# A change to a kernel

A Trainium2 kernel in raw Bass. Each change is traced through the code before it is run; then its result is given, and at the end why.

## The inputs

From the reference program:

~~~python
D_MODEL = 1024
BATCH = 1
SEQ = 256
DEPTH = 1
A_HEADS = 8
A_HEAD_DIM = 64
IDX_HEADS = 8
IDX_DIM = 32
TOPK_MAX = 256
Q_BLOCK = 128
REL_BUCKETS = 32
REL_MAX_DIST = 128
B_HEADS = 4
B_KEY_DIM = 128
B_VAL_DIM = 128
CHUNK = 64
N_EXPERTS = 32
TOP_K = 4
D_FF = 1024
SWIGLU_LIMIT = 7.0
SWIGLU_ALPHA = 1.702
EXPERT_BLOCK = 256
EPS = 1e-6
A_WIDTH = A_HEADS * A_HEAD_DIM
B_WIDTH = B_HEADS * B_VAL_DIM
IN_SPLITS = (A_WIDTH, A_WIDTH, A_WIDTH,
             IDX_HEADS * IDX_DIM, IDX_HEADS, IDX_DIM,
             B_HEADS * B_KEY_DIM, B_HEADS * B_KEY_DIM,
             B_WIDTH, B_WIDTH,
             D_MODEL, D_MODEL)
IN_WIDTH = sum(IN_SPLITS)
kernel_name = "hybrid_dsa_hgrn2_moe_block"
_drawn_inputs = setup_inputs
def setup_inputs(seed: int = 0) -> dict:
    key = jax.random.key(seed)
    ks = jax.random.split(key, 18)
    nrm = jax.random.normal
    f32 = jnp.float32
    return {
        "x": nrm(ks[0], (BATCH, SEQ, D_MODEL), f32),
        "w_in": nrm(ks[1], (DEPTH, D_MODEL, IN_WIDTH), f32) * D_MODEL ** -0.5,
        "w_up_a": nrm(ks[2], (DEPTH, A_WIDTH, D_MODEL), f32) * A_WIDTH ** -0.5,
        "w_up_b": nrm(ks[3], (DEPTH, B_WIDTH, D_MODEL), f32) * B_WIDTH ** -0.5,
        "w_out": nrm(ks[4], (DEPTH, D_MODEL, D_MODEL), f32) * D_MODEL ** -0.5,
        "norm_mix": 1.0 + 0.1 * nrm(ks[5], (DEPTH, D_MODEL), f32),
        "norm_ffn": 1.0 + 0.1 * nrm(ks[6], (DEPTH, D_MODEL), f32),
        "norm_final": 1.0 + 0.1 * nrm(ks[7], (D_MODEL,), f32),
        "hgrn_norm": 1.0 + 0.1 * nrm(ks[8], (DEPTH, B_HEADS, B_VAL_DIM), f32),
        "lb_logits": 0.5 * nrm(ks[9], (DEPTH + 1, B_HEADS * B_KEY_DIM), f32),
        "rel_bias": 0.5 * nrm(ks[10], (REL_BUCKETS, A_HEADS), f32),
        "w_router": nrm(ks[11], (DEPTH, D_MODEL, N_EXPERTS), f32) * D_MODEL ** -0.5,
        "b_router": 0.01 * nrm(ks[12], (DEPTH, N_EXPERTS), f32),
        "w_gu": nrm(ks[13], (DEPTH, N_EXPERTS, D_MODEL, 2 * D_FF), f32) * D_MODEL ** -0.5,
        "b_gu": 0.01 * nrm(ks[14], (DEPTH, N_EXPERTS, 2 * D_FF), f32),
        "w_down": nrm(ks[15], (DEPTH, N_EXPERTS, D_FF, D_MODEL), f32) * D_FF ** -0.5,
        "b_down": 0.01 * nrm(ks[16], (DEPTH, N_EXPERTS, D_MODEL), f32),
    }
def setup_inputs(seed=0):
    import zlib
    import numpy as np
    out = dict(_drawn_inputs(seed))
    spreads = {}
    factors = {'b_gu': 8.0, 'b_down': 8.0}
    for name, (base, spread) in spreads.items():
        noise = np.random.default_rng([zlib.crc32(name.encode()), seed]).standard_normal(out[name].shape)
        drawn = base * np.exp(spread * noise) if base else spread * noise
        out[name] = __import__('jax').numpy.asarray(drawn.astype(out[name].dtype))
    for name, factor in factors.items():
        out[name] = (out[name] * factor).astype(out[name].dtype)
    return out
~~~

## The kernel

This version passes the check below. Parts that the changes do not touch are left out, as marked.

~~~python
import math
from contextlib import ExitStack
import numpy as np
import concourse.bass as bass
from concourse import mybir
F32 = mybir.dt.float32
F32R = mybir.dt.float32r
I32 = mybir.dt.int32
U32 = mybir.dt.uint32
ALU = mybir.AluOpType
ACT = mybir.ActivationFunctionType
AX = mybir.AxisListType
P = 128
D, S = 1024, 256
NT = S // P
NJ = D // P
AH, AD = 8, 64
IH, ID = 8, 32
TOPK = min(256, S // 4)
BH, BD = 4, 128
NE, TOP_K, FF = 32, 4, 1024
BUCKETS, MAX_DIST = 32, 128
EPS = 1e-6
LIMIT, ALPHA = 7.0, 1.702
SLOTS = 64
MAX_ITEMS = NE + S * TOP_K // SLOTS
TAB = 64
NONCAUSAL = -3.0e38
TAKEN = -3.3e38
DROPPED = -1.0e30
PITCH = S + P - 1
SHIFTS = 32
IN_COLS = {"iq": 1536, "aq": 0, "ak": 512, "av": 1024, "bq": 1832, "bf": 2344, "bi": 2856,
           "bg": 3368, "ga0": 3880, "ga1": 4392, "gb0": 4904, "gb1": 5416}
ORDER = ["iq", "aq", "ak", "av", "bq", "bf", "bi", "bg", "ga0", "ga1", "gb0", "gb1"]
IDX_W = IH * ID + IH + ID
RING = 6
SLOTS_IN_RING = 7
CHUNK = 4096
HALF = CHUNK // 2
N_PRE = len(ORDER) + 4
RAW = 3
# ... lines 43 to 48 stand in the diff
    if chunk < SPLIT:
        return chunk % RAW
    if chunk < OUT0:
        return chunk % 2
    return RAW - 1 if chunk == OUT0 else RING - 1
def turn_of(chunk):
    return sum(slot_of(n) == slot_of(chunk) for n in range(SPLIT) if n <= chunk)
def half_turn(chunk):
    return (chunk - SPLIT) // 2 + 1
def parts_before(chunk):
# ... lines 59 to 66 stand in the diff
    if dist < exact:
        return max(dist, 0)
    return min(exact + int(math.log(dist / exact) / math.log(MAX_DIST / exact) * (BUCKETS - exact)),
               BUCKETS - 1)
def shape_constants():
    i = np.arange(P)
    cols = np.full((P, 1), -0.5, np.float32)
    consts = np.concatenate([
        np.eye(P), i[:, None] < i[None, :], np.ones((P, P)),
        np.where(i[None, :] <= i[:, None], 0.0, NONCAUSAL),
        np.broadcast_to(np.arange(S + SLOTS), (P, S + SLOTS)), cols,
        i[:, None] % NE == np.arange(NE)[None, :]], axis=1).astype(np.float32)
    levels = np.zeros((P, LEVELS, P // 2), np.int32)
    for l in range(LEVELS):
        size = 1 << l
        odd = i[(i // size) % 2 == 1]
        levels[:, l, :] = ((i[:, None] // (2 * size) == odd[None, :] // (2 * size))
                           & ((i[:, None] // size) % 2 == 0))
    onehot = np.zeros((BUCKETS, PITCH + 1), np.float32)
    for c in range(PITCH):
        onehot[t5_bucket(S - 1 - c), c] = 1.0
    return consts, levels.reshape(P, LEVELS * P // 2), onehot
def build(nc, x, w_in, w_up_a, w_up_b, w_out, norm_mix, norm_ffn, norm_final, hgrn_norm, lb_logits,
          rel_bias, w_router, b_router, w_gu, b_gu, w_down, b_down, consts, levels, onehot, out):
    ctx = ExitStack()
    with ctx:
        def sb(name, words, dt=F32, parts=P):
            return ctx.enter_context(nc.sbuf_tensor(name, [parts, words], dt))
        def sem(name):
            return ctx.enter_context(nc.semaphore(name))
        with ExitStack() as views:
            def rounded(name, words):
                return views.enter_context(nc.sbuf_tensor(name, [P, words], F32R))
            slot_r = [rounded(f"slot_r{s}", CHUNK) for s in range(SLOTS_IN_RING)]
            x_r, hT_r, hg_r, qk_r, idx_r, work_r = (rounded(name, words) for name, words in (
                ("x_r", NT * D), ("hT_r", NJ * S), ("hg_r", 4096), ("qk_r", CHUNK), ("idx_r", 1536),
# ... lines 103 to 108 stand in the diff
        hg = sb("hg", 4096)
        qk_silu = sb("qk_silu", CHUNK)
        idx_region = sb("idx_region", 1536)
        work = sb("work", NT * D)
        work0 = sb("work0", AH * P)
        va_region = sb("va_region", NT * 512)
        score = sb("score", S + P)
        sig_ab = sb("sig_ab", CHUNK)
        bias_vb = sb("bias_vb", CHUNK)
        cst = sb("cst", 4 * P + S + SLOTS + 1 + NE)
        lvl = sb("lvl", LEVELS * P // 2, I32)
        tiny = sb("tiny", 488)
        itiny = sb("itiny", 8 * NT, U32)
        qk_region, silu_g = qk_silu[:, 0:3072], qk_silu[:, 3072:CHUNK]
# ... lines 123 to 128 stand in the diff
        rel_rows = nc.dram_tensor("rel_rows", (AH, SHIFTS, PITCH + 1), F32)
        def banks(a, b):
            return psum[:, a:b, :].rearrange("p b n -> p (b n)")
        ident, before, ones, noncausal = (cst[:, i * P:(i + 1) * P] for i in range(4))
        iota = cst[:, 4 * P:4 * P + S + SLOTS]
        minus_half = cst[:, 4 * P + S + SLOTS:4 * P + S + SLOTS + 1]
        expert_ident = cst[:, 4 * P + S + SLOTS + 1:4 * P + S + SLOTS + 1 + NE]
        xr = x_sb[:, :].rearrange("p (r d) -> p r d", r=NT)
        hT = hg[:, 0:2048].rearrange("p (j t) -> p j t", j=NJ)
        hT_high = hT_r[:, :].rearrange("p (j t) -> p j t", j=NJ)
        hT_low = x_r[:, :].rearrange("p (j t) -> p j t", j=NJ)
        x_high, x_low, ident_r = x_r[:, :], work_r[:, :], idx_r[:, 1024:1024 + P]
        merged_high, merged_low = hT_high, hT_low
        h2T = hT_region[:, :].rearrange("p (j t) -> p j t", j=NJ)
        perm = work[:, :].rearrange("p (r j q) -> p r j q", r=NT, j=NJ)
        relu1 = work[:, :].rearrange("p (h s) -> p h s", h=AH)
        relu0 = work0[:, :].rearrange("p (h s) -> p h s", h=AH)
        probs = {0: relu0, 1: relu1}
        qT = qk_region[:, 0:1024].rearrange("p (m t) -> p m t", m=4)
        kT = qk_region[:, 1024:2048].rearrange("p (m t) -> p m t", m=4)
        mixT = qk_region[:, 0:1024].rearrange("p (g t) -> p g t", t=P)
        crossT = qk_region[:, 1024:1536].rearrange("p (h t) -> p h t", h=BH)
        y_a_high, y_a_low = qk_r[:, 2048:3072], idx_r[:, 0:1024]
# ... lines 152 to 159 left out
        bias1 = bias_region[:, 0:2048].rearrange("p (h s) -> p h s", h=AH)
        bias0 = bias_region[:, 2048:3072].rearrange("p (h s) -> p h s", h=AH)
        pT0 = bias_region[:, 0:2048].rearrange("p (h q) -> p h q", h=AH)
        pT1 = bias_region[:, 2048:3072].rearrange("p (h q) -> p h q", h=AH)
        bias_gu, bias_dn = va_region[:, :], x_sb[:, FF:FF + 512]
        oh_dist = hprod[0:BUCKETS, 0:PITCH + 1]
        rel_sb = hprod[0:BUCKETS, 512:512 + AH]
        rel_row = hprod[0:AH, 576:576 + PITCH + 1]
# ... lines 168 to 171 left out
        xg_sb, final_gain = x_sb[:, 0:512], work0[:, 0:D]
# ... lines 173 to 188 left out
        row_max, den = {r: take(AH) for r in range(NT)}, {r: take(AH) for r in range(NT)}
# ... lines 190 to 192 left out
        r_top = take(NT * 8).rearrange("p (r k) -> p r k", r=NT)
        r_idx = take(NT * 8).rearrange("p (r k) -> p r k", r=NT)
        r_neg, r_den = take(NT), take(NT)
        r_gate = take(NT * TOP_K).rearrange("p (r k) -> p r k", r=NT)
        sel_pad = take((NT + 1) * NE)
        sel = sel_pad[:, 0:NT * NE].rearrange("p (r e) -> p r e", r=NT)
        gates = take(NT * NE).rearrange("p (r e) -> p r e", r=NT)
        pos = take(NT * NE).rearrange("p (r e) -> p r e", r=NT)
        n_over, cum, le = score[:, S:S + NE], score[:, S + NE:S + 2 * NE], score[:, S + 2 * NE:S + 4 * NE]
        odd_steps, half_over = le[0:1, 0:MAX_ITEMS // 2 - NE // 2], le[0:1, NE - 1:NE]
        g_ffn = take(NJ)
        over = MAX_ITEMS - NE + 1
        over_le = work0[0:1, 256:256 + over * NE].rearrange("p (k e) -> p k e", k=over)
        over_e, over_before, over_none = (le[0:1, i * over:(i + 1) * over] for i in range(3))
        choice = work0[:, 0:256].rearrange("p (r k e) -> p r k e", r=NT, k=TOP_K)
        choice_g = work0[:, 256:512].rearrange("p (r k e) -> p r k e", r=NT, k=TOP_K)
        merge_b = work0[:, 0:512]
        x_in = [sem("x_in0"), sem("x_in1")]
        consts_in, gain_in, params_in, rel_in, cell_zero = (
            sem("consts_in"), sem("gain_in"), sem("params_in"), sem("rel_in"), sem("cell_zero"))
        rel_stored, bias_in = sem("rel_stored"), sem("bias_in")
        w_loaded = [sem(f"w_loaded{s}") for s in range(SLOTS_IN_RING)]
        w_used = [sem(f"w_used{s}") for s in range(SLOTS_IN_RING)]
# ... lines 216 to 223 stand in the diff
        xn_ready, xT_done, hT_ready = sem("xn_ready"), sem("xT_done"), sem("hT_ready")
        hT_high_ready, hT_low_ready, x_back = sem("hT_high_ready"), sem("hT_low_ready"), sem("x_back")
        x_parts_ready = sem("x_parts_ready")
        high_ready, low_ready = sem("high_ready"), sem("low_ready")
        y_a_low_ready, y_b_high_ready, y_b_low_ready = (
            sem("y_a_low_ready"), sem("y_b_high_ready"), sem("y_b_low_ready"))
        evacuated = [sem("evacuated0"), sem("evacuated1")]
        rel_done, rel_row_ready = sem("rel_done"), sem("rel_row_ready")
        sig_ready = sem("sig_ready")
        score_mm, relu_ready, masks_ready, bias_ready = (
            sem("score_mm"), sem("relu_ready"), sem("masks_ready"), sem("bias_ready"))
        logits_mm, logits_ready, max_ready, exp_ready, probs_ready = (
            sem("logits_mm"), sem("logits_ready"), sem("max_ready"), sem("exp_ready"), sem("probs_ready"))
        probsT_mm, probsT_ready, ya_mm, ya_ready = (
            sem("probsT_mm"), sem("probsT_ready"), sem("ya_mm"), sem("ya_ready"))
        lb_shifted, lb_exp, dve_step = sem("lb_shifted"), sem("lb_exp"), sem("dve_step")
        hgrn_ready, diag_mm, level_ready, level_mm, mix_ready = (
            sem("hgrn_ready"), sem("diag_mm"), sem("level_ready"), sem("level_mm"), sem("mix_ready"))
        o_mm, o_squared, o_squares, o_rs_ready, o_normed, yb_mm, yb_ready = (
            sem(n) for n in ("o_mm", "o_squared", "o_squares", "o_rs_ready", "o_normed",
                             "yb_mm", "yb_ready"))
        up_a_mm, up_a_ready = sem("up_a_mm"), sem("up_a_ready")
        merge_mm, merge_ready, out_mm = sem("merge_mm"), sem("merge_ready"), sem("out_mm")
        merged_high_ready, merged_low_ready = sem("merged_high_ready"), sem("merged_low_ready")
        ffn_gain_in, gu_bias_in, down_bias_in, final_gain_in = (
            sem(n) for n in ("ffn_gain_in", "gu_bias_in", "down_bias_in", "final_gain_in"))
        h2T_ready, h2T_ready_act = sem("h2T_ready"), sem("h2T_ready_act")
        h2_ready, h2T_mm, router_mm, router_max, router_exp, sel_ready, pos_mm = (
            sem(n) for n in ("h2_ready", "h2T_mm", "router_mm", "router_max",
                             "router_exp", "sel_ready", "pos_mm"))
        table_ready, last_trip_ready = sem("table_ready"), sem("last_trip_ready")
        h2_ready_act, wr_ready, pick0_ready = sem("h2_ready_act"), sem("wr_ready"), sem("pick0_ready")
        xg_mm, xg_rows_ready, gates_ready, gatesT_mm, gatesT_ready = (
            sem(n) for n in ("xg_mm", "xg_rows_ready", "gates_ready", "gatesT_mm", "gatesT_ready"))
        pick_ready, comb_ready, gate_ready, act_ready = (
            sem(n) for n in ("pick_ready", "comb_ready", "gate_ready", "act_ready"))
        sigm_ready, xg_ready, actT_ready, combT_ready, y_ready = (
            sem(n) for n in ("sigm_ready", "xg_ready", "actT_ready", "combT_ready", "y_ready"))
# ... lines 262 to 268 stand in the diff
        out_ready_act, gained = sem("out_ready_act"), sem("gained")
        w_in_v = w_in[0].rearrange("(p j) n -> p j n", j=NJ)
        up_v = [w[0].rearrange("(m p) n -> p m n", p=P) for w in (w_up_a, w_up_b)]
        out_v = w_out[0].rearrange("(m p) n -> p m n", p=P)
        gu_v = w_gu[0].rearrange("e (p j) n -> e p j n", j=NJ)
        down_v = w_down[0].rearrange("e (p m) n -> e p m n", m=NJ)
        def slot_in(n):
            w = IDX_W if n == 0 else 512
            return ring[:, slot_of(n), 0:NJ * w].rearrange("p (j n) -> p j n", j=NJ)
        def split_parts(n, form):
# ... lines 279 to 285 stand in the diff
        def slot4(s):
            return homes[s].rearrange("p (m n) -> p m n", m=4)
        def slot_gu(p, c, b, half):
            return homes[GU_HOME[p][c]].rearrange("p (j b m h q) -> p j b h m q", j=2, b=2, h=2, q=4)[:, :, b, half]
        block = ctx.enter_context(nc.Block())
        @block.sync
        def _(sp):
            for r in range(NT):
                sp.dma_start(xr[:, r, :], x[0, r * P:(r + 1) * P, :]).then_inc(x_in[r], 16)
            for n in range(SPLIT):
                s = slot_of(n)
                if n == 1:
                    for dst, src in [
                        (tiny_lb, lb_logits), (g_hgrn, hgrn_norm), (lvl[:, :], levels),
                        (router_b, b_router.partition_broadcast(P).rearrange("p a e -> p (a e)")),
                    ]:
                        sp.dma_start(dst, src).then_inc(params_in, 16)
                if n == 2:
                    sp.wait_ge(rel_row_ready, 1)
                    sp.dma_start(rel_rows.ap(), rel_row.unsqueeze(1).broadcast_to([AH, SHIFTS, PITCH + 1])).then_inc(
                        rel_stored, 16)
                if n == RAW + 1:
                    sp.wait_ge(rel_stored, 16)
                    for r, dst in ((1, bias1), (0, bias0)):
                        keys = (r + 1) * P
                        for a in range(0, P, SHIFTS):
                            src = bass.AP(rel_rows, S - 1 - r * P - a,
                                          [[PITCH, SHIFTS], [SHIFTS * (PITCH + 1), AH], [1, keys]])
                            sp.dma_start(dst[a:a + SHIFTS], src).then_inc(bias_in, 16)
# ... lines 315 to 323 stand in the diff
            for n in range(SPLIT, OUT0):
                s = slot_of(n)
                for half in range(2):
                    if n < SPLIT + 2:
                        sp.wait_ge(w_used[s], turn_of(n))
                    else:
                        sp.wait_ge(half_used[s][half], half_turn(n) - 1)
                    if n < len(ORDER):
                        c0, j0 = IN_COLS[ORDER[n]], 4 * half
                        sp.dma_start(slot_in(n)[:, j0:j0 + 4, :], w_in_v[:, j0:j0 + 4, c0:c0 + 512]).then_inc(
                            half_loaded[s][half], 16)
                    else:
                        m0 = 2 * half
                        sp.dma_start(slot4(s)[:, m0:m0 + 2, :], up_v[n - UP_A][:, m0:m0 + 2, :]).then_inc(
                            half_loaded[s][half], 16)
                if n == SPLIT + 1:
                    for c in range(2):
# ... lines 341 to 375 stand in the diff
            def reload_down1(e, p, used):
                sp.wait_ge(y_mm, used + 1)
                load_down(e, p, 1)
            with sp.Fori(0, FREE // 2) as t:
                for p in range(2):
                    reload_gu(t * 2 + (p + 2), p, t + 1)
                    reload_down0(t * 2 + (p + 2), p, t * 2 + (p + 1))
# ... lines 383 to 391 stand in the diff
            last_trip = sp.value_load(table[0:1, 2 * TAB:2 * TAB + 1], min_val=NE // 2 - 1, max_val=MAX_ITEMS // 2 - 1)
            with sp.Fori(AHEAD // 2 + 1, last_trip) as t:
                for p in range(2):
                    e = sp.value_load(table[0:1, bass.ds(t * 2 + p, 1)], min_val=0, max_val=NE - 1)
                    reload_gu(e, p, t)
                    reload_down0(e, p, t * 2 + (p - 1))
                    reload_down1(e, p, t * 2 + p)
            t = last_trip
            downs_before = sp.value_load(table[0:1, 2 * TAB + 1:2 * TAB + 2], min_val=NE - 3, max_val=MAX_ITEMS - 3)
            e = sp.value_load(table[0:1, bass.ds(t * 2, 1)], min_val=0, max_val=NE - 1)
            reload_gu(e, 0, t)
# ... lines 403 to 410 stand in the diff
            reload_down0(e, 1, t * 2)
            sp.wait_ge(y_mm, t * 2 + 2)
            for k in range(2):
                src = down_v[bass.ds(e, 1), :, 4 + 2 * k:6 + 2 * k, :].rearrange("e p m n -> (e p) m n")
                sp.dma_start(slot4(DOWN_HOME[1][1])[:, 2 * k:2 * k + 2, :], src).then_inc(last_down_loaded[k], 16)
            for r in range(NT):
                sp.wait_ge(out_ready, r + 1)
                sp.dma_start(out[0, r * P:(r + 1) * P, 0:512], out_sb[:, r, 0:512]).then_inc(out_stored, 16)
            sp.wait_ge(out_stored, 32 * NT)
        @block.tensor
        def _(pe):
            mm = nc.tensor.matmul
            def transposes(src, bank0, done):
                for r in range(NT):
                    if r:
                        keep_warm(4, 7)
                    pe.wait_ge(*src(r))
                    dst = banks(bank0 + 2 * r, bank0 + 2 * r + 2).rearrange("p (j t) -> p j t", j=NJ)
                    for j in range(NJ):
                        last = nc.tensor.transpose(dst[:, j, :], perm[:, r, j, :], ident)
                    last.then_inc(done, 1)
            def low_part(n, half=0):
# ... lines 433 to 492 left out
            def project(n, half):
# ... lines 494 to 497 left out
                if n < SPLIT:
                    last = half_tok(n, half) if ORDER[n] == "av" else half_T(n, half)
                    if half:
                        last.then_inc(w_used[slot_of(n)], 1)
                else:
                    last = rows_tok(n, half) if ORDER[n] == "bi" else rows_T(n, half)
                    last.then_inc(half_used[slot_of(n)][half], 1)
# ... lines 505 to 510 left out
            mm(psum[0:AH, 7, 0:PITCH + 1], rel_sb, oh_dist, start=True, stop=True).then_inc(rel_done, 1)
            pe.wait_ge(hT_ready, NT)
            pe.wait_ge(w_loaded[slot_of(0)], 16)
# ... lines 514 to 524 left out
            last.then_inc(w_used[slot_of(0)], 1)
# ... lines 526 to 541 left out
            def probs_T(rnd):
                dst = banks(4, 6).rearrange("p (g q) -> p g q", q=P)
                for g in range(8):
                    src = probs[0][:, g, :] if rnd == 2 else \
                        probs[1][:, 4 * rnd + g // 2, (g % 2) * P:(g % 2 + 1) * P]
                    last = nc.tensor.transpose(dst[:, g, :], src, ident)
                last.then_inc(probsT_mm, 1)
            def values():
                dst = banks(4, 6).rearrange("p (m q) -> p m q", m=4)
                for h in range(AH):
# ... lines 552 to 668 left out
            last.then_inc(half_used[slot_of(UP_A)][1], 1)
            pe.wait_ge(y_b_high_ready, 1)
            pe.wait_ge(y_b_low_ready, 1)
            pe.wait_ge(high_ready, parts_before(UP_B) + 2)
            low_part(UP_B, 1)
            halves = [(r, half) for r in range(NT) for half in range(2)]
            def residual():
                pe.wait_ge(x_parts_ready, 3)
                for r, half in halves:
                    cols = slice(r * D + half * 512, r * D + (half + 1) * 512)
# ... lines 679 to 683 left out
            for m in range(NJ):
# ... lines 685 to 688 left out
                last = up(UP_B, m, y_b_high, y_b_low)
# ... lines 690 to 727 left out
            last.then_inc(w_used[slot_of(OUT0)], 1)
# ... lines 729 to 771 left out
            def gate_up(i, p, c, jj, b):
                j = 2 * c + jj
                a = ((j % 4) * 2 + j // 4) * SLOTS
                for half in range(2):
                    last = mm(psum[half * 64:half * 64 + 64, b, :], xgT_sb[:, a:a + SLOTS],
                              slot_gu(p, c, b, half)[:, jj], start=(j == 0), stop=(j == NJ - 1),
# ... lines 778 to 782 left out
                    for half in range(2):
                        rows = slice((2 * b + half) * NE, (2 * b + half + 1) * NE)
                        mm(psum[half * 64:half * 64 + 64, b, :], which_expert[rows, :],
                           bias_gu[rows, :].rearrange("p (m h q) -> p h m q", h=2, q=4)[:, half],
                           start=False, stop=False, skip_group_check=True)
            def act_T(i):
                pe.wait_ge(act_ready, i + 1)
                for c in range(4):
                    last = nc.tensor.transpose(psum[:, 2, c * P:(c + 1) * P], act_sb[:, c * P:(c + 1) * P], ident)
                last.then_inc(actT_mm, 1)
            def comb_T():
                for r in range(NT):
                    tr = nc.tensor.transpose(psum[:, 0, r * P:(r + 1) * P], comb[:, r, :], ident)
                tr.then_inc(combT_mm, 1)
            def down(p, m):
                a = (m % 4) * P + (m // 4) * SLOTS
                for half in range(2):
                    last = mm(psum[half * 64:half * 64 + 64, 2, :], actT_sb[:, a:a + SLOTS],
                              slot4(DOWN_HOME[p][m // 4])[:, m % 4, half * 512:(half + 1) * 512], start=(m == 0),
                              stop=(m == NJ - 1), skip_group_check=True)
                return last
            def item(t, p):
# ... lines 805 to 817 stand in the diff
                for r, half in halves:
                    combine(r, half)
                pe.wait_ge(pick_ready, i + 2)
                gather(0)
                act_T(i)
                gather(1)
                comb_T()
                pe.wait_ge(actT_ready, i + 1)
                pe.wait_ge(down0_loaded[p], t * 16 + 16)
                for m in range(4):
                    last = down(p, m)
                last.then_inc(down_used, 1)
                pe.wait_ge(xg_rows_ready, i + 2)
                gather_T()
                pe.wait_ge(down1_loaded, i * 16 + 16)
                for m in range(4, 8):
                    last = down(p, m)
                last.then_inc(y_mm, 1)
            with pe.Fori(0, last_trip) as t:
                item(t, 0)
                item(t, 1)
            t = last_trip
            item(t, 0)
            i = t * 2 + 1
            pe.wait_ge(xg_ready, i + 1)
            for r in range(NT):
                last = nc.tensor.transpose(psum[:, 3, r * P:(r + 1) * P], gates4[:, r].rearrange("p g e -> p (g e)"),
# ... lines 845 to 855 stand in the diff
                    for r, half in halves:
                        rows = slice((2 * r + half) * NE, (2 * r + half + 1) * NE)
                        mm(psum[:, 4 + 2 * r + half, :], gatesT_sb[rows, r * P:(r + 1) * P], bias_dn[rows, :],
# ... lines 859 to 870 stand in the diff
            act_T(i)
            comb_T()
            pe.wait_ge(actT_ready, i + 1)
            pe.wait_ge(down0_loaded[1], t * 16 + 16)
            for m in range(NJ):
                if m >= 4 and m % 2 == 0:
                    pe.wait_ge(last_down_loaded[(m - 4) // 2], i * 16 + 16 if m == 6 else 16)
                last = down(1, m)
            last.then_inc(y_mm, 1)
            pe.wait_ge(y_ready, last_trip * 2 + 3)
            for r, half in halves:
                combine(r, half).then_inc(all_mm, 1)
        @block.scalar
        def _(act):
            f = nc.scalar.activation
            act.dma_start(cst[:, :], consts).then_inc(consts_in, 16)
            act.dma_start(g_mix, norm_mix[0].rearrange("(p j) -> p j", j=NJ)).then_inc(gain_in, 16)
            act.wait_ge(cell_zero, 1)
            f(row_max[0][:, 1:2], row_max[0][:, 0:1], ACT.Square)
            act.dma_start(oh_dist, onehot).then_inc(rel_in, 16)
            act.dma_start(rel_sb, rel_bias).then_inc(rel_in, 16)
            junk = hT_region[:, 0:D]
# ... lines 893 to 896 left out
            def take_high(n, half=0):
                s = slot_of(n)
                if n < SPLIT:
                    act.wait_ge(w_loaded[s], 16 * turn_of(n))
                    f(slot_r[high_slot(n)][:, :], ring[:, s, :], ACT.Copy).then_inc(high_ready, 1)
                else:
                    act.wait_ge(half_loaded[s][half], 16 * half_turn(n))
                    words = slice(half * HALF, (half + 1) * HALF)
                    f(slot_r[high_slot(n)][:, words], ring[:, s, words], ACT.Copy).then_inc(high_ready, 1)
# ... lines 906 to 912 left out
            def chunk_done(n):
                if n < SPLIT:
                    act.wait_ge(w_used[slot_of(n)], turn_of(n))
                else:
                    act.wait_ge(half_used[slot_of(n)][1], half_turn(n))
# ... lines 918 to 943 left out
            for n, r in enumerate((1, 0)):
                act.wait_ge(max_ready, n + 1)
                for h in range(AH):
# ... lines 947 to 952 left out
            def copy_probsT(rnd):
                act.wait_ge(probsT_mm, rnd + 1)
                src = banks(4, 6).rearrange("p (h s q) -> p h s q", h=4, s=2)
                f(pT0[:, 4 * rnd:4 * rnd + 4, P:S], src[:, :, 0, :], ACT.Copy)
                f(pT1[:, 4 * rnd:4 * rnd + 4, :], src[:, :, 1, :], ACT.Copy).then_inc(probsT_ready, 1)
# ... lines 958 to 963 left out
            for r in range(NT):
                act.dma_start(work[:, r * D:(r + 1) * D], x[0, r * P:(r + 1) * P, :]).then_inc(x_back, 16)
# ... lines 966 to 968 left out
            f(pT0[:, :, 0:P], banks(4, 6).rearrange("p (h q) -> p h q", h=AH), ACT.Copy).then_inc(probsT_ready, 1)
# ... lines 970 to 994 left out
            def out_w_to_high(c, part):
                words = slice(part * HALF, (part + 1) * HALF)
                f(out_high_words[c][:, words], ring[:, slot_of(OUT0 + c), words], ACT.Copy).then_inc(high_ready, 1)
            act.wait_ge(w_loaded[slot_of(OUT0)], 16 * (turn_of(SPLIT - 1) + 1))
# ... lines 999 to 1007 left out
            act.wait_ge(w_loaded[slot_of(OUT1)], 16)
# ... lines 1009 to 1015 left out
            for n in range(2 * NT):
# ... lines 1017 to 1026 left out
                f(work0[:, 512:1024], psum[:, 4 + n, :], ACT.Square, scale=D ** -0.5,
# ... lines 1028 to 1058 left out
            for n in range(2 * NT):
                act.wait_ge(all_mm, n + 1)
                f(hg[:, n * 512:(n + 1) * 512], psum[:, 4 + n, :], ACT.Square, scale=D ** -0.5,
                  accum_out=ms[:, n:n + 1]).then_inc(final_ss, 1)
            for r in range(NT):
                act.wait_ge(gained, 2 * (r + 1))
                act.wait_ge(final_rs, r + 1)
                f(out_sb[:, r, 512:D], out_sb[:, r, 512:D], ACT.Copy, scale=rs[:, r:r + 1]).then_inc(out_ready_act, 1)
                act.wait_ge(out_ready_act, r + 1)
                act.dma_start(out[0, r * P:(r + 1) * P, 512:D], out_sb[:, r, 512:D]).then_inc(out_stored, 16)
        @block.vector
        def _(dve):
# ... lines 1071 to 1088 left out
            v.tensor_copy(rel_row, psum[0:AH, 7, 0:PITCH + 1]).then_inc(rel_row_ready, 1)
# ... lines 1090 to 1098 left out
            def take_low(n, half=0):
                dve.wait_ge(high_ready, parts_before(n) + half + 1)
                words = slice(0, CHUNK) if n < SPLIT else slice(half * HALF, (half + 1) * HALF)
                v.tensor_tensor(slot_r[slot_of(n)][:, words], ring[:, slot_of(n), words],
                                slot_r[high_slot(n)][:, words].bitcast(F32), ALU.subtract).then_inc(low_ready, 1)
# ... lines 1104 to 1111 left out
            dve.wait_ge(w_used[slot_of(0)], 1)
# ... lines 1113 to 1144 left out
            def biased_logits(n, r, bias):
# ... lines 1146 to 1148 left out
                v.scalar_tensor_tensor(probs[r], banks(4, 8)[:, 0:AH * keys].rearrange("p (h s) -> p h s", h=AH),
# ... lines 1150 to 1175 left out
            def next_level(l, products):
# ... lines 1177 to 1186 left out
                pairs = products.rearrange("p (n a) -> p n a", a=2)
# ... lines 1188 to 1192 left out
                v.tensor_tensor(q2[:, :, 1, :], q2[:, :, 1, :], bc(pairs[:, :, 0:1], [P, nb, size]), ALU.mult)
                v.tensor_tensor(grown, pairs[:, :, 0], pairs[:, :, 1], ALU.mult)
                v.tensor_tensor(k2[:, :, 0, :], k2[:, :, 0, :], bc(pairs[:, :, 1:2], [P, nb, size]),
# ... lines 1196 to 1198 left out
            def normalise(n, r):
# ... lines 1200 to 1202 left out
                v.tensor_tensor(probs[r], probs[r], bc(den[r].unsqueeze(2), [P, AH, keys]),
# ... lines 1204 to 1242 left out
            def out_w_to_low(c, part):
                words = slice(part * HALF, (part + 1) * HALF)
                dve.wait_ge(high_ready, parts_before(OUT0 + c) + part + 1)
                v.tensor_tensor(out_low_words[c][:, words], ring[:, slot_of(OUT0 + c), words],
                                out_high_words[c][:, words].bitcast(F32), ALU.subtract).then_inc(low_ready, 1)
            for n in range(2):
                dve.wait_ge(evacuated[n], len(ORDER) // 2)
            for b in range(NJ // 2):
# ... lines 1251 to 1253 left out
                else:
                    dve.wait_ge(half_used[slot_of(UP_A)][1], half_turn(UP_A))
# ... lines 1256 to 1365 left out
            def next_pick(i):
                e_next = dve.value_load(table[0:1, bass.ds(i + 1, 1)], min_val=0, max_val=NE - 1)
                s0_next = dve.value_load(table[0:1, bass.ds(i + (TAB + 1), 1)], min_val=0, max_val=S)
                dve.wait_ge(xg_mm, i + 1)
                for r in range(NT):
                    last = v.tensor_scalar(pick[:, r, :], iota[:, bass.ds(s0_next, SLOTS)],
                                           pos[:, r, bass.ds(e_next, 1)], rs[:, r:r + 1], ALU.is_equal, ALU.mult)
                last.then_inc(pick_ready, 1)
            def item(t, p, last_one=False):
                i = t * 2 + p
                if not last_one:
                    next_pick(i)
                e = dve.value_load(table[0:1, bass.ds(i, 1)], min_val=0, max_val=NE - 1)
                s0 = dve.value_load(table[0:1, bass.ds(i + TAB, 1)], min_val=0, max_val=S)
                dve.wait_ge(y_mm, i + 1)
                for r in range(NT):
                    v.tensor_scalar(comb[:, r, :].rearrange("p (a s) -> p a s", a=2),
                                    bc(iota[:, bass.ds(s0, SLOTS)].unsqueeze(1), [P, 2, SLOTS]),
                                    pos[:, r, bass.ds(e, 1)], gates[:, r, bass.ds(e, 1)], ALU.is_equal, ALU.mult)
                v.tensor_copy(which_expert, bc(expert_ident[:, bass.ds(e, 1)], [P, SLOTS])).then_inc(comb_ready, 1)
                if last_one:
                    dve.wait_ge(gatesT_mm, 1)
# ... lines 1388 to 1394 stand in the diff
                dve.wait_ge(moe_dve, i * 2 + 2)
                dve.wait_ge(sigm_ready, i + 1)
                v.tensor_tensor(act_sb.rearrange("p (q m) -> p m q", q=4), lin_sb.rearrange("p (m q) -> p m q", q=4),
                                sig_sb.rearrange("p (m q) -> p m q", q=4), ALU.mult).then_inc(act_ready, 1)
                if not last_one:
                    rows_to_columns(i + 2)
            with dve.Fori(0, last_trip) as t:
                item(t, 0)
                item(t, 1)
            item(last_trip, 0)
            item(last_trip, 1, last_one=True)
            dve.wait_ge(final_gain_in, 16)
            for n in range(2 * NT):
                dve.wait_ge(final_ss, n + 1)
                cols = slice((n % 2) * 512, (n % 2 + 1) * 512)
                v.tensor_tensor(out_sb[:, n // 2, cols], psum[:, 4 + n, :], final_gain[:, cols],
                                ALU.mult).then_inc(gained, 1)
            for r in range(NT):
                dve.wait_ge(gained, 2 * r + 1)
                dve.wait_ge(final_rs, r + 1)
                v.tensor_scalar(out_sb[:, r, 0:512], out_sb[:, r, 0:512], rs[:, r:r + 1], None,
                                ALU.mult).then_inc(out_ready, 1)
        @block.gpsimd
        def _(pool):
            g = nc.gpsimd
            steps = [0]
            def root(dst, src, width, n, done):
                g.tensor_scalar(src, src, 1.0 / width, EPS, ALU.mult, ALU.add).then_inc(pool_step, 1)
                steps[0] += 1
                pool.wait_ge(pool_step, steps[0])
                g.tensor_tensor(dst, src, minus_half.broadcast_to([P, n]), ALU.pow).then_inc(done, 1)
# ... lines 1426 to 1428 left out
            for r in range(NT):
                pool.wait_ge(squares, r + 1)
                root(rs[:, r:r + 1], ss[:, r:r + 1], D, 1, rs_ready)
            pool.wait_ge(bias_in, 16 * 2 * P // SHIFTS)
            for n, (sc, bias, keys) in enumerate(((score1, bias1, S), (score0, bias0, P))):
                pool.wait_ge(masks_ready, n + 1)
                g.tensor_tensor(bias, bias, sc.unsqueeze(1).broadcast_to([P, AH, keys]), ALU.add).then_inc(bias_ready, 1)
# ... lines 1436 to 1457 left out
def kernel(**inputs):
# ... lines 1459 to 1464 left out
    arrays["in_rel_bias"] = np.ascontiguousarray(
        inputs["rel_bias"].reshape(BUCKETS, AH // 2, 2).transpose(0, 2, 1).reshape(BUCKETS, AH))
# ... lines 1467 to 1474 left out
~~~

## The check

Each version is built for the chip and then run in the instruction-level simulator with its race detector on. The run must end, and the outputs must be finite and agree with the reference within bounds. A version can fail by a data race, a semaphore race, a deadlock, NaN or inf, wrong values, a read of memory that it has not written, or a refusal by the build. The simulator fills memory that was never written with NaN and refuses most reads of bytes that still belong to an earlier tile.

## Change 1, to the kernel above

~~~diff
--- before.py
+++ after.py
@@ -43,6 +43,7 @@
 SPLIT = 6
 UP_A, UP_B, OUT0, OUT1 = range(len(ORDER), N_PRE)
 LEVELS = 7
+BEFORE_SIG = SLOTS_IN_RING * CHUNK + 3 * NT * D + 4096 + CHUNK + 1536 + AH * P + NT * 512 + S + P
 def slot_of(chunk):
     if chunk == 0:
         return SLOTS_IN_RING - 1
@@ -59,8 +60,8 @@
     return chunk - 1 if chunk <= SPLIT else SPLIT - 1 + 2 * (chunk - SPLIT)
 def high_slot(chunk):
     return RAW + slot_of(chunk)
-GU_HOME = [[6, 3, 0, 8], [7, 2, 9, 1]]
-DOWN_HOME = [[4, 10], [5, 10]]
+GU_HOME = [[0, 1, 2, 3], [7, 9, 4, 5]]
+DOWN_HOME = [[6, 8], [10, 8]]
 FREE, AHEAD = 10, 16
 def t5_bucket(dist):
     exact = BUCKETS // 2
@@ -103,6 +104,9 @@
                 ("work_r", NT * D)))
             rounded("small_r", AH * P + NT * 512 + S + P + CHUNK)
             vb_r = rounded("vb_r", CHUNK)
+        with ExitStack() as views:
+            views.enter_context(nc.sbuf_tensor("ahead_of_pair", [P, BEFORE_SIG], F32))
+            sig_vb = views.enter_context(nc.sbuf_tensor("sig_vb", [P, 2 * CHUNK], F32))
         ring = ctx.enter_context(nc.sbuf_tensor("ring", [P, SLOTS_IN_RING, CHUNK], F32))
         x_sb = sb("x_sb", NT * D)
         hT_region = sb("hT_region", NJ * S)
@@ -123,6 +127,8 @@
         sig_a, sig_b = sig_ab[:, 0:NJ * S], sig_ab[:, NJ * S:CHUNK]
         bias_region, vb_region = bias_vb[:, 0:3072], bias_vb[:, 3072:CHUNK]
         homes = [ring[:, n, :] for n in range(SLOTS_IN_RING)] + [sig_ab[:, :], qk_silu[:, :], bias_vb[:, :], hg[:, :]]
+        gu_pair = [[ring[:, 2 * n:2 * n + 2, :].rearrange("p s w -> p (s w)") for n in range(2)],
+                   [sig_vb[:, :], ring[:, 4:6, :].rearrange("p s w -> p (s w)")]]
         wr_sb = lvl[:, 0:NJ * NE].bitcast(F32)
         table = score[0:1, 0:2 * TAB + 2].bitcast(I32)
         psum = ctx.enter_context(nc.psum_tensor("psum", [P, 8, 512], F32))
@@ -216,8 +222,8 @@
         half_loaded = [[sem(f"half_loaded{s}{h}") for h in range(2)] for s in range(2)]
         half_used = [[sem(f"half_used{s}{h}") for h in range(2)] for s in range(2)]
         wT_ready, wT_mm = sem("wT_ready"), sem("wT_mm")
-        gu_loaded = [[sem(f"gu_loaded{p}{c}") for c in range(4)] for p in range(2)]
-        gu_used = [[sem(f"gu_used{p}{c}") for c in range(4)] for p in range(2)]
+        gu_loaded = [[sem(f"gu_loaded{p}{n}") for n in range(2)] for p in range(2)]
+        gu_used = [[sem(f"gu_used{p}{n}") for n in range(2)] for p in range(2)]
         down0_loaded, down1_loaded = [sem(f"down0_loaded{p}") for p in range(2)], sem("down1_loaded")
         down_used, router_w_in = sem("down_used"), sem("router_w_in")
         squares, rs_ready, pool_step = sem("squares"), sem("rs_ready"), sem("pool_step")
@@ -262,7 +268,7 @@
         gather_mm, actT_mm, combT_mm, y_mm, all_mm = (
             sem(n) for n in ("gather_mm", "actT_mm", "combT_mm", "y_mm", "all_mm"))
         moe_dve, gate_mm = sem("moe_dve"), sem("gate_mm")
-        last_gu_loaded = [sem("last_gu_loaded"), gu_loaded[1][3]]
+        last_gu_loaded = [sem("last_gu_loaded0"), sem("last_gu_loaded1")]
         last_down_loaded = [sem("last_down_loaded"), down1_loaded]
         final_ss, final_rs, out_ready, out_stored = (
             sem(n) for n in ("final_ss", "final_rs", "out_ready", "out_stored"))
@@ -279,7 +285,7 @@
             return [slot_r[s][:, :].rearrange(form[0], **form[1]) for s in (high_slot(n), slot_of(n))]
         IN_FORM = ("p (j n) -> p j n", {"j": NJ})
         UP_FORM = ("p (m n) -> p m n", {"m": 4})
-        out_high_words = [vb_r[:, :], slot_r[slot_of(UP_B)][:, :]]
+        out_high_words = [vb_r[:, :], slot_r[high_slot(UP_B)][:, :]]
         out_low_words = [slot_r[slot_of(OUT0)][:, :], slot_r[slot_of(OUT1)][:, :]]
         out_high, out_low = ([w.rearrange("p (m n) -> p m n", m=4) for w in words]
                              for words in (out_high_words, out_low_words))
@@ -315,9 +321,9 @@
                 if n > RAW:
                     sp.wait_ge(w_used[s], turn_of(n) - 1)
                 if n == RAW + 2:
-                    sp.wait_ge(w_used[GU_HOME[0][0]], 1)
-                    src = gu_v[0:1, :, 0:2, :].rearrange("e p j n -> (e p) j n")
-                    sp.dma_start(homes[GU_HOME[0][0]].rearrange("p (j n) -> p j n", j=2), src).then_inc(gu_loaded[0][0], 16)
+                    sp.wait_ge(w_used[DOWN_HOME[0][0]], 1)
+                    src = down_v[0:1, :, 0:4, :].rearrange("e p m n -> (e p) m n")
+                    sp.dma_start(slot4(DOWN_HOME[0][0]), src).then_inc(down0_loaded[0], 16)
                 c0 = IN_COLS[ORDER[n]]
                 w = IDX_W if n == 0 else 512
                 sp.dma_start(slot_in(n), w_in_v[:, :, c0:c0 + w]).then_inc(w_loaded[s], 16)
@@ -341,35 +347,38 @@
                         sp.wait_ge(w_used[RAW - 1], turn_of(SPLIT - 1))
                         sp.dma_start(slot4(slot_of(OUT0 + c)), out_v[:, 4 * c:4 * c + 4, :]).then_inc(
                             w_loaded[slot_of(OUT0 + c)], 16)
-            def load_gu(e, p, c):
+            def load_chunk(e, p, c):
                 src = gu_v[bass.ds(e, 1), :, 2 * c:2 * c + 2, :].rearrange("e p j n -> (e p) j n")
-                sp.dma_start(homes[GU_HOME[p][c]].rearrange("p (j n) -> p j n", j=2), src).then_inc(gu_loaded[p][c], 16)
+                sp.dma_start(homes[GU_HOME[p][c]].rearrange("p (j n) -> p j n", j=2), src).then_inc(gu_loaded[p][c // 2], 16)
+            def load_pair(e, p, n):
+                src = gu_v[bass.ds(e, 1), :, 4 * n:4 * n + 4, :].rearrange("e p j n -> (e p) (j n)")
+                sp.dma_start(gu_pair[p][n], src).then_inc(gu_loaded[p][n], 16)
             def load_down(e, p, c):
                 src = down_v[bass.ds(e, 1), :, 4 * c:4 * c + 4, :].rearrange("e p m n -> (e p) m n")
                 sp.dma_start(slot4(DOWN_HOME[p][c]), src).then_inc(down1_loaded if c else down0_loaded[p], 16)
             sp.wait_ge(half_used[slot_of(UP_A)][1], half_turn(UP_A))
-            load_gu(0, 0, 1)
-            load_gu(0, 0, 2)
+            load_chunk(0, 0, 0)
+            load_chunk(0, 0, 3)
             sp.wait_ge(yb_ready, 1)
-            load_gu(0, 0, 3)
+            load_down(0, 0, 1)
             sp.wait_ge(merge_mm, NJ // 2)
-            load_down(0, 0, 0)
-            load_down(0, 0, 1)
+            load_chunk(0, 0, 1)
+            load_down(1, 1, 0)
             sp.wait_ge(merged_low_ready, NJ // 2)
-            load_gu(1, 1, 0)
+            load_chunk(1, 1, 0)
             sp.wait_ge(w_used[slot_of(OUT0)], turn_of(SPLIT - 1) + 1)
-            load_gu(1, 1, 1)
-            load_gu(1, 1, 2)
+            load_chunk(0, 0, 2)
+            load_chunk(1, 1, 1)
             sp.wait_ge(out_mm, 2 * NT)
-            load_gu(1, 1, 3)
-            load_down(1, 1, 0)
+            load_chunk(1, 1, 2)
+            load_chunk(1, 1, 3)
             for g in range(4):
                 sp.dma_start(bias_dn[g * NE:(g + 1) * NE, :], b_down[0][:, (g % 2) * 512:(g % 2 + 1) * 512]).then_inc(
                     down_bias_in, 16)
-            def reload_gu(e, p, used, chunks=range(4)):
-                for c in chunks:
-                    sp.wait_ge(gu_used[p][c], used)
-                    load_gu(e, p, c)
+            def reload_gu(e, p, used, pairs=range(2)):
+                for n in pairs:
+                    sp.wait_ge(gu_used[p][n], used)
+                    load_pair(e, p, n)
             def reload_down0(e, p, used):
                 sp.wait_ge(down_used, used)
                 load_down(e, p, 0)
@@ -383,9 +392,9 @@
                     reload_down1(t * 2 + (p + 1), p, t * 2 + (p + 1))
             with sp.Fori(FREE // 2, AHEAD // 2) as t:
                 for p in range(2):
-                    reload_gu(t * 2 + (p + 2), p, t + 1, range(0, 2))
+                    reload_gu(t * 2 + (p + 2), p, t + 1, range(0, 1))
                     reload_down1(t * 2 + (p + 1), p, t * 2 + (p + 1))
-                    reload_gu(t * 2 + (p + 2), p, t + 1, range(2, 4))
+                    reload_gu(t * 2 + (p + 2), p, t + 1, range(1, 2))
                     reload_down0(t * 2 + (p + 2), p, t * 2 + (p + 1))
             reload_down1(AHEAD + 1, 1, AHEAD + 1)
             sp.wait_ge(table_ready, 1)
@@ -403,8 +412,9 @@
             reload_down0(e, 0, downs_before)
             reload_down1(e, 0, t * 2)
             e = sp.value_load(table[0:1, bass.ds(t * 2 + 1, 1)], min_val=0, max_val=NE - 1)
-            reload_gu(e, 1, t, range(3))
-            sp.wait_ge(gu_used[1][3], t)
+            reload_gu(e, 1, t, range(0, 1))
+            sp.wait_ge(gu_used[1][1], t)
+            load_chunk(e, 1, 2)
             for jj in range(2):
                 src = gu_v[bass.ds(e, 1), :, 6 + jj:7 + jj, :].rearrange("e p j n -> (e p) (j n)")
                 sp.dma_start(homes[GU_HOME[1][3]][:, jj * HALF:(jj + 1) * HALF], src).then_inc(last_gu_loaded[jj], 16)
@@ -805,13 +815,15 @@
                 i = t * 2 + p
                 pe.wait_ge(xg_ready, i + 1)
                 for c in range(4):
-                    pe.wait_ge(gu_loaded[p][c], t * 16 + 16)
+                    if c % 2 == 0:
+                        pe.wait_ge(gu_loaded[p][c // 2], t * 16 + 32)
                     for b in range(2):
                         for jj in range(2):
                             last = gate_up(i, p, c, jj, b)
                         if c == 3 and b == 0:
                             last.then_inc(gate_mm, 1)
-                    last.then_inc(gu_used[p][c], 1)
+                    if c % 2:
+                        last.then_inc(gu_used[p][c // 2], 1)
                     if c == 2:
                         gate_up_bias(i)
                 pe.wait_ge(y_ready, i + 1)
@@ -845,11 +857,13 @@
                                            ident)
             last.then_inc(gatesT_mm, 1)
             for c in range(3):
-                pe.wait_ge(gu_loaded[1][c], t * 16 + 16)
+                if c % 2 == 0:
+                    pe.wait_ge(gu_loaded[1][c // 2], t * 16 + 32)
                 for b in range(2):
                     for jj in range(2):
                         last = gate_up(i, 1, c, jj, b)
-                last.then_inc(gu_used[1][c], 1)
+                if c == 1:
+                    last.then_inc(gu_used[1][0], 1)
                 if c == 0:
                     pe.wait_ge(down_bias_in, 64)
                     pe.wait_ge(gatesT_ready, 1)
@@ -859,12 +873,12 @@
                            start=False, stop=True, skip_group_check=True)
             gate_up_bias(i)
             for jj in range(2):
-                pe.wait_ge(last_gu_loaded[jj], t * 16 + 16 if jj else 16)
+                pe.wait_ge(last_gu_loaded[jj], 16)
                 for b in range(2):
                     last = gate_up(i, 1, 3, jj, b)
                     if jj == 1 and b == 0:
                         last.then_inc(gate_mm, 1)
-            last.then_inc(gu_used[1][3], 1)
+            last.then_inc(gu_used[1][1], 1)
             pe.wait_ge(y_ready, i + 1)
             for r, half in halves:
                 combine(r, half)
@@ -1388,7 +1402,7 @@
                     v.tensor_copy(gatesT_sb, psum[:, 3, 0:NT * P]).then_inc(gatesT_ready, 1)
                 dve.wait_ge(gate_mm, i + 1)
                 v.tensor_scalar(gate_sb, psum[:, 0, :], LIMIT, None, ALU.min).then_inc(gate_ready, 1)
-                dve.wait_ge(gu_used[p][3], t + 1)
+                dve.wait_ge(gu_used[p][1], t + 1)
                 v.tensor_scalar(lin_sb, psum[:, 1, :], LIMIT, -LIMIT, ALU.min, ALU.max).then_inc(moe_dve, 1)
                 dve.wait_ge(moe_dve, i * 2 + 1)
                 v.scalar_tensor_tensor(lin_sb, lin_sb, 1.0, gate_sb, ALU.add, ALU.mult).then_inc(moe_dve, 1)
~~~

### Trace

1. Hunks in order.
- `BEFORE_SIG`: a word count used as a pad.
- `GU_HOME` becomes [[0,1,2,3],[7,9,4,5]]; `DOWN_HOME` becomes [[6,8],[10,8]].
- `ahead_of_pair`, `sig_vb`: a released alias of 2·CHUNK words.
- `gu_pair`: ring 0:2, ring 2:4, `sig_vb`, ring 4:6.
- `gu_loaded`, `gu_used`: two per parity instead of four.
- `last_gu_loaded`: two separate semaphores.
- `out_high_words[1]`: slot 1 to slot 4 (`slot_of(UP_B)` = 13 % 2 = 1; `high_slot` = 4).
- SP at `n == RAW + 2`: down chunk 0 of expert 0 into slot 6.
- SP prologue: `load_chunk`, `load_pair`, reordered loads, `reload_gu` by pair.
- SP second loop: ranges of pairs.
- SP tail: pair 0, then chunk 2, then two halves.
- PE `item` and PE tail: waits `t * 16 + 32`, increments per pair.
- DVE: waits on `gu_used[p][1]`.

2. Does `sig_vb` land on `sig_ab` and `bias_vb`? Allocated before `sig_ab`: ring 28672, `x_sb` 2048, `hT_region` 2048, `hg` 4096, `qk_silu` 4096, `idx_region` 1536, `work` 2048, `work0` 1024, `va_region` 1024, `score` 384, total 46976. `BEFORE_SIG` = 28672 + 6144 + 4096 + 4096 + 1536 + 1024 + 1024 + 384 = 46976. The sums agree. `sig_ab` and `bias_vb` are adjacent and are homes 7 and 9, matching `GU_HOME[1][0:2]`. The alias is released before `ring` is allocated, so space does not grow. `load_pair` writes under the name `sig_vb` and `gate_up` reads under `sig_ab` and `bias_vb`. The bytes are identical if padding matches; the single 187,904-byte pad is a multiple of 512 bytes, as is every part. Pair n holds j = 4n..4n+3, 8192 words, so chunk 2n fills the first home and 2n+1 the second.

3. Prologue writes against the last users of each home.
- Slot 6 waits `w_used[6] >= 1`, which the PE increments after chunk 0.
- Slots 0 and 3 are the low and high parts of UP_A (`slot_of(12)` = 0); `half_used[0][1]` covers both.
- Home 8 (`qk_silu`) follows `yb_ready`, the wait that guarded home 8 before.
- After `merge_mm >= 4`: slot 1 (UP_B low) and home 10 (`hg`). UP_B is finished there, since the old code overwrote slot 4 (UP_B high) at this wait. Slot 1 no longer receives the OUT1 high part.
- Home 7 after `merged_low_ready`; slot 2 (OUT0 low) and home 9 (`vb_r`, OUT0 high) after `w_used[2]`.
- Slot 4 (now OUT1 high) and slot 5 (OUT1 low) after `out_mm >= 4`.

No overwrite comes early.

4. `out_w_to_high(1, part)` now writes slot 4, which `up(UP_B, …)` reads. The ACT waits that guard it lie in lines left out. The old target, slot 1, was read by the same `up` calls, so a wait for the end of those matmuls frees both slots. SP writes slot 4 only after `out_mm`.

5. Counts on `gu_loaded` at trip 0. Each prologue chunk does `then_inc(gu_loaded[p][c // 2], 16)`: [0][0] gets chunks 0 and 1, [0][1] gets 3 and 2, [1][0] gets 0 and 1, [1][1] gets 2 and 3. Each reaches 32, and the PE waits `0 * 16 + 32`. Could a third DMA fill the count? `reload_gu` first waits `gu_used[p][n] >= 1`, which the PE increments only after that wait. So 32 means both chunks landed.

6. Middle trips. Each `load_pair` adds 16. At t = 1 the PE needs 48; SP trip 0 loads expert 2+p after `gu_used >= 1`, giving 48. The SP loops t = 0..7 bring the count to 32 + 8·16 = 160, which serves PE trip 8 (128 + 32). The third loop starts at 9 with `gu_used >= 9` and gives 176 = 144 + 32. `gu_used[p][n]` rises once per trip, after the last matmul of c = 1 or c = 3. The Trainium skill, "TensorE: Matmul & The Clock Gate", states that matmuls start and finish in program order, so that increment covers both homes. DVE's `gu_used[p][1] >= t + 1` fires on the same instruction as the old `gu_used[p][3]`. Down counts: `down0_loaded[0]`, `down0_loaded[1]` and `down1_loaded` each get 16 in the prologue, as before. Every SP wait in these loops is on PE work whose loads were issued earlier, so no cycle forms.

7. Last trip, T = `last_trip`. `reload_gu(e, 1, t, range(0, 1))` gives [1][0] = 16T + 32, matching the PE wait at c = 0. On [1][1] the count before the tail is 16(T−1) + 32. After `gu_used[1][1] >= T`, `load_chunk(e, 1, 2)` adds 16 and reaches 16T + 32, the PE wait at c = 2. The two halves of slot 5 go to `last_gu_loaded0` and `last_gu_loaded1`, each incremented once and waited at 16. The same `gu_used[1][1]` wait frees slots 4 and 5. Each PE wait is met by exactly one DMA.

8. Memory types of the moved homes. The `slot_r` views are float32r aliases of the ring; `out_high_words[1]` stays such a view of the same shape. `load_pair` is float32 to float32 on SP, with no cast. Its source `(j n)` over four rows of 2048 is contiguous per partition, 32 KiB, and `(e p)` gives 128 partitions. Semaphores: eight fewer, one more.

9. Home 10 (`hg`) now holds down chunk 0 of parity 1, last read by `down(1, m)` for m < 4 in the tail. ACT writes `hg[:, n * 512:…]` after `all_mm >= n + 1`, which comes from `combine` matmuls later in PE order. Home 8 is shared by both parities as down chunk 1, guarded by `y_mm >= used + 1`, and the tail halves wait `y_mm >= t * 2 + 2`. Can the final outputs collide with a home? `out_sb` is defined in lines left out; its writers wait on `final_ss`, which follows `all_mm`. Small MoE buffers (`act_sb`, `comb`, `pick`) are also defined in lines left out; the set of homes, 0 to 10, is unchanged, so none of them is newly overlapped by a weight load.

10. `hg` is first overwritten at `merge_mm >= 4`, exactly where the old `load_down(0, 0, 1)` wrote home 10. `bias_vb` and `sig_ab` keep their waits. The step closes on those unchanged lines.

11. Forecast. All counts match on the first, middle and last trips, and every overwrite follows a wait on its last reader. The riskiest new access is `load_pair(e, 1, 0)` through `sig_vb`. Its address is fixed by `BEFORE_SIG`, it is ordered by `sp.wait_ge(gu_used[p][n], used)` before, and by `pe.wait_ge(gu_loaded[p][c // 2], t * 16 + 32)` after. A residual risk is the two prologue DMAs sharing one semaphore, closed by the wait for the full 32. The version is expected to pass.

Verdict before the run: it passes the check (chance of passing: 80 in 100).

### Result

The version read memory that it had not written, or went out of bounds.

~~~text
RuntimeError: Attempt to read data for sbuf tensor sig_ab (id: 33) accessed memory that's potentially conflicting with
  - sig_vb (line 109, 
~~~

## Trying a fix

The message, which is cut after "(line 109,", says that a read through `sig_ab` met bytes held by `sig_vb`. In the failing version `load_pair(e, 1, 0)` writes `gu_pair[1][0]`, which is `sig_vb[:, :]`, while `gate_up` reads `slot_gu(1, c, b, half)` through `homes[7]` and `homes[9]`, still `sig_ab[:, :]` and `bias_vb[:, :]`. The prologue's `load_chunk` uses those old names, so only the first pair reload makes the names differ. The new `gu_pair` entry set it off; the address sum 46976 is sound, but equal bytes are not enough. A repair needs one name for all expert-weight writes and reads there. `homes` feeds both `load_chunk` and `slot_gu`, so its entries 7 and 9 are the place; `bias_vb` would fail next otherwise. The ring pairs already share the name `ring`.

~~~diff
--- before.py
+++ after.py
@@ -127,5 +127,6 @@
         sig_a, sig_b = sig_ab[:, 0:NJ * S], sig_ab[:, NJ * S:CHUNK]
         bias_region, vb_region = bias_vb[:, 0:3072], bias_vb[:, 3072:CHUNK]
-        homes = [ring[:, n, :] for n in range(SLOTS_IN_RING)] + [sig_ab[:, :], qk_silu[:, :], bias_vb[:, :], hg[:, :]]
+        homes = [ring[:, n, :] for n in range(SLOTS_IN_RING)] + [
+            sig_vb[:, 0:CHUNK], qk_silu[:, :], sig_vb[:, CHUNK:2 * CHUNK], hg[:, :]]
         gu_pair = [[ring[:, 2 * n:2 * n + 2, :].rearrange("p s w -> p (s w)") for n in range(2)],
                    [sig_vb[:, :], ring[:, 4:6, :].rearrange("p s w -> p (s w)")]]
~~~

Prologue chunks, pair reloads and `gate_up` reads of homes 7 and 9 now all go through `sig_vb`, while `sig_a`, `sig_b` and the bias views keep their names for the earlier phase. Addresses, counts and space do not change. The new risk is the prologue writing half of `sig_vb` while `vb_r` is still read in the other half, but `ring` and `slot_r` already overlap that way. A fault in left-out guards or on the last trip could still be hidden. Chance of passing: 87 in 100.

The patched version passed the check.

The run confirms that one tensor name for the expert weights in homes 7 and 9 satisfies the check; it was not run on a chip. The patch only quiets the check: addresses, transfers and waits stay as they were. It gives up nothing of the change. The overlap with `sig_ab` and `bias_vb` still rests on `BEFORE_SIG`, which has to be kept equal to the sizes allocated before them.

## Why change 1 failed

The deciding rule comes from the check's last sentence: in the simulator most reads of bytes must go through the tensor that last wrote them, whatever their address. Before the change, `load_gu` and `slot_gu` both went through `homes`, so writer and reader shared a name in every trip. By the word count the addresses coincide, and `gu_used` and `gu_loaded` order the accesses, so only the checker objects; a chip was not run.

The trace in hindsight. Step 2 wrote down the fault: "`load_pair` writes under the name `sig_vb` and `gate_up` reads under `sig_ab` and `bias_vb`." It then closed on "The bytes are identical if padding matches", as if equal addresses satisfied the simulator.

The printed code showed the mismatch. Three entries of `gu_pair` are slices of `ring`, the tensor that `homes` also reads. In the failing version, `sig_vb[:, :]` is the one entry whose tensor no printed line reads by name.

Step 11 picked the right access, `load_pair(e, 1, 0)`, but closed it with an address and two waits, none of which concerns ownership. The sums in step 2 recount correctly, as do the semaphore values of steps 5 to 7, and the patched version keeps them all.

To carry over. When a change adds an SBUF tensor over the bytes of live tensors, list for each later read the tensor name under which those bytes were last written, trip by trip. For most reads, matching addresses and correct waits do not satisfy the simulator if writer and reader are different tensors.
